# A change to a kernel

A Trainium2 kernel in raw Bass. Each change is traced through the code before it is run; then its result is given, and at the end why.

## The inputs

From the reference program:

~~~python
D_MODEL = 1024
BATCH = 1
SEQ = 2048
DEPTH = 1
DEC_BATCH = 8
DEC_SEQ = 4
PAST_LEN = 16384
PAGE_SIZE = 128
N_META = 16
W_A = D_MODEL // 2
W_B = D_MODEL - W_A
A_HEADS = 8
A_HEAD_DIM = W_A // A_HEADS
CONV_W = 4
RG_C = 8.0
B_HEADS = 4
B_DK = W_B // B_HEADS
B_DV = W_B // B_HEADS
CHUNK = 64
D_FF = 4 * D_MODEL
IN_COLS = 2 * W_A + 4 * W_B
EPS = 1e-6
F_MIN = 1e-30
kernel_name = "hymba_rglru_hgrn2_decoder_step"
_drawn_inputs = setup_inputs
def setup_inputs(seed: int = 0) -> dict:
    key = jax.random.key(seed)
    ks = jax.random.split(key, 24)
    nrm = jax.random.normal
    f32 = jnp.float32
    u_a = jax.random.uniform(ks[13], (DEPTH, W_A), f32, 0.9, 0.999)
    return {
        "x_prompt": nrm(ks[0], (BATCH, SEQ, D_MODEL), f32),
        "x_sample": nrm(ks[1], (DEC_BATCH, DEC_SEQ, D_MODEL), f32),
        "state_rglru_h": 0.5 * nrm(ks[2], (DEPTH, DEC_BATCH, W_A), f32),
        "state_rglru_conv": nrm(ks[3], (DEPTH, DEC_BATCH, CONV_W - 1, W_A), f32),
        "state_hgrn2": 0.3 * nrm(ks[4], (DEPTH, DEC_BATCH, B_HEADS, B_DK, B_DV), f32),
        "meta_tokens": nrm(ks[5], (N_META, D_MODEL), f32),
        "ln_mix": 1.0 + 0.02 * nrm(ks[6], (DEPTH, D_MODEL), f32),
        "w_in": nrm(ks[7], (DEPTH, D_MODEL, IN_COLS), f32) * D_MODEL ** -0.5,
        "conv_w": nrm(ks[8], (DEPTH, CONV_W, W_A), f32) * CONV_W ** -0.5,
        "conv_b": 0.02 * nrm(ks[9], (DEPTH, W_A), f32),
        "w_rg_a": nrm(ks[10], (DEPTH, A_HEADS, A_HEAD_DIM, A_HEAD_DIM), f32) * A_HEAD_DIM ** -0.5,
        "b_rg_a": 0.02 * nrm(ks[11], (DEPTH, A_HEADS, A_HEAD_DIM), f32),
        "w_rg_x": nrm(ks[12], (DEPTH, A_HEADS, A_HEAD_DIM, A_HEAD_DIM), f32) * A_HEAD_DIM ** -0.5,
        "b_rg_x": 0.02 * nrm(ks[14], (DEPTH, A_HEADS, A_HEAD_DIM), f32),
        "rg_lambda": jnp.log(u_a / (1.0 - u_a)),
        "hgrn_lb": 0.5 * nrm(ks[15], (DEPTH, W_B), f32),
        "hgrn_norm": 1.0 + 0.02 * nrm(ks[16], (DEPTH, B_DV), f32),
        "w_out": nrm(ks[17], (DEPTH, D_MODEL, D_MODEL), f32) * D_MODEL ** -0.5,
        "ln_mlp": 1.0 + 0.02 * nrm(ks[18], (DEPTH, D_MODEL), f32),
        "w_up": nrm(ks[19], (DEPTH, D_MODEL, D_FF), f32) * D_MODEL ** -0.5,
        "w_down": nrm(ks[20], (DEPTH, D_FF, D_MODEL), f32) * D_FF ** -0.5,
        "ln_final": 1.0 + 0.02 * nrm(ks[21], (D_MODEL,), f32),
    }
def setup_inputs(seed=0):
    import zlib
    import numpy as np
    out = dict(_drawn_inputs(seed))
    spreads = {}
    factors = {'meta_tokens': 4.618,
     'b_rg_a': 8.0,
     'b_rg_x': 8.0,
     'hgrn_norm': 6.452,
     'ln_mlp': 3.385,
     'ln_final': 2.757}
    for name, (base, spread) in spreads.items():
        noise = np.random.default_rng([zlib.crc32(name.encode()), seed]).standard_normal(out[name].shape)
        drawn = base * np.exp(spread * noise) if base else spread * noise
        out[name] = __import__('jax').numpy.asarray(drawn.astype(out[name].dtype))
    for name, factor in factors.items():
        out[name] = (out[name] * factor).astype(out[name].dtype)
    return out
~~~

## The kernel

This version passes the check below. Parts that the changes do not touch are left out, as marked.

~~~python
from contextlib import ExitStack
import numpy as np
import concourse.bass as bass
from concourse import mybir
F32 = mybir.dt.float32
F32R = mybir.dt.float32r
I32 = mybir.dt.int32
ALU = mybir.AluOpType
ACT = mybir.ActivationFunctionType
P = 128
DM = 1024
KB = DM // P
META, SEQ = 16, 2048
NSEQ, SLEN = 8, 4
NSMP = NSEQ * SLEN
HEADS = 4
CH = 128
LEVELS = 7
DIRECT = 6
TAPS = 4
FF_GROUPS = 4
EPS = 1e-6
F_MIN = 1e-30
QSCALE = float(P) ** -0.5
TH = [1024, META + SEQ - 1024 + NSMP]
NP = [1024, META + SEQ - 1024]
TAIL = NP[1] - 1024
T8 = TAIL + NSMP
TMAX = TH[1]
TILES = [[(0, 512), (512, 512)], [(0, 358), (358, 358), (716, 356)]]
NT = [2, 3]
NCH = 8
BLOCKS = 96
V, G, XA, F, Q = range(5)
GA0, OUT0, MLP0 = 20, 24, 32
OUT_ORDER = [0, 1, 2, 4, 5, 6, 7, 3]
PC = {}
# ... lines 38 to 42 left out
NPARAM = _at
def unit_no(p, blk, t):
    return p * BLOCKS * NT[0] + blk * NT[p] + t
def tile_no(p, t, b):
    return KB * (NT[0] * p + t) + b + 1
def final_no(p, m, t):
    return KB * NT[0] * p + m * NT[p] + t + 1
def sum_no(p, m, t):
    return (KB - 1) * NT[0] * p + (m - 1) * NT[p] + t + 1
def post_no(p, kind, i, t):
    base = p * 16 * NT[0]
    return base + (i * 3 + kind) * NT[p] + t if kind < 3 else base + (12 + i) * NT[p] + t
RG_STEPS = [
# ... lines 56 to 58 left out
]
def rg_at(p, i, name):
    return p * 4 * len(RG_STEPS[0]) + i * len(RG_STEPS[p]) + RG_STEPS[p].index(name) + 1
S_STEPS = [["s0", "s1", "s2", "s3", "s5", "s6", "s7"],
           ["vm", "s0", "s1", "s2", "s3", "s5", "s6", "s7", "smul"]]
def s_at(p, i, name):
    return p * 4 * len(S_STEPS[0]) + i * len(S_STEPS[p]) + S_STEPS[p].index(name) + 1
O_STEPS = 4
PREP_STEPS = 25
PIECES = ["VT", "D"] + [f"L{l}" for l in range(1, 8)] + ["KT", "U", "O", "SS", "S1", "S2", "S3"]
SLOTS = [dict(zip(range(16), PIECES)),
         dict(zip([0, 4, 5, 6, 8, 9, 10, 12, 13, 14, 15, 16, 18, 19, 21, 22], PIECES))]
GATE_SLOT = [16, 24]
SQUARES_AFTER = {1: [0], 2: [1], 3: [2], 4: [3], 5: [4, 5], 6: [6, 7]}
RS_SLOT = [7, 1]
FINAL_SLOTS = {3: ("NF", 0), 4: ("FN", 0), 5: ("FN", 1), **{8 + b: ("FY", b) for b in range(8)}}
# ... lines 75 to 92 left out
                    s += 1
    return out
def aux_uses(p, name):
    if name in ("FN", "FY", "S1", "S2", "S3"):
        return 0
    if name in ("RS", "N2", "NF"):
        return NT[p]
    if name == "GATE":
        return 2 * NT[p]
    if name[0] == "L":
        return 1 + (p == 1 and int(name[1]) <= 4)
    if name == "U":
        return 2 + 3 * p
    return 2 + p
def number_aux():
    at, n, seen = {}, 0, []
    for p in range(2):
        order = [(name, i) for *_, pieces in schedule(p) for name, i in pieces] + [("N2", 0)] + [("NF", 0)] * p
        for name, i in order:
            own = p
            if name == "NF":
                own = len(seen)
                seen.append(name)
            at[(own, name, i)] = n
            n += aux_uses(own, name)
    return at
AUX = number_aux()
def build(nc, ins, outs):
    (xT, wall, par_d, wra_d, wrx_d, h0_d, cs_d, ss_d, ident_d, mask_d, smask_d) = ins
    (y_d, hp_d, cp_d, sp_d, hs_d, csn_d, ssn_d) = outs
    kept_hi = nc.dram_tensor("kept_hi", [BLOCKS, P, DM], F32, kind="Internal").ap()
    kept_lo = nc.dram_tensor("kept_lo", [BLOCKS, P, DM], F32, kind="Internal").ap()
    with ExitStack() as ctx:
        def sb(name, shape, dt=F32, stack=ctx):
            return stack.enter_context(nc.sbuf_tensor(name, shape, dt))
        def sem(name):
            return ctx.enter_context(nc.semaphore(name))
        a_hi = sb("a_hi", [P, KB, TMAX], F32R)
        a_lo = sb("a_lo", [P, KB, TMAX], F32R)
        xy = sb("xy", [P, KB, TMAX])
        w_st = sb("w_st", [P, 2, DM])
# ... lines 134 to 138 left out
        ident = sb("ident", [P, P])
        ones = sb("ones", [P, P])
        par = sb("par", [P, NPARAM])
        eps = sb("eps", [P, 1])
        sp = sb("sp", [P, 4, 4])
        lbv = sb("lbv", [P, 2, 4])
        hprev = sb("hprev", [P, 4])
        xhist = sb("xhist", [P, 4, TAPS - 1])
        w_ra = sb("w_ra", [P, 4, P])
        w_rx = sb("w_rx", [P, 4, P])
        with ExitStack() as r:
# ... lines 150 to 153 left out
            gate = sb("gate", [P, 2, TMAX], stack=r)
            with ExitStack() as r2:
                xs = sb("xs", [P, KB, TMAX], stack=r2)
            v_tok = sb("v_tok", [P, 9, P], stack=r)
            k_tok = sb("k_tok", [P, 9, P], stack=r)
            attn = sb("attn", [P, TMAX], stack=r)
            s_in = sb("s_in", [P, 9, P], stack=r)
            s_smp = sb("s_smp", [P, NSEQ, P], stack=r)
# ... lines 162 to 164 left out
            ea = sb("ea", [P, TMAX], stack=r)
# ... lines 166 to 175 left out
        ge = xc
        sq = [q, k]
        rf = gate[:, 1, :]
        bank = [ctx.enter_context(nc.psum_tensor(f"bank{j}", [P, 512], F32)) for j in range(4)]
        aux = [ctx.enter_context(nc.psum_tensor(f"aux{j}", [P, 512], F32)) for j in range(4)]
        w_in = [sem("w_in0"), sem("w_in1")]
        w_split = sem("w_split")
        w_ready = sem("w_ready")
# ... lines 184 to 187 left out
        aux_done = sem("aux_done")
        aux_free = [sem(f"aux_free{j}") for j in range(4)]
# ... lines 190 to 210 left out
        s_load = sem("s_load")
        s_store = sem("s_store")
        rg_step = sem("rg_step")
        rg_act = sem("rg_act")
        o_inv = sem("o_inv")
        y_hi = sem("y_hi")
        y_ready = sem("y_ready")
        b_act = sem("b_act")
        b_lo_ready = sem("b_lo_ready")
# ... lines 220 to 225 left out
        stored = sem("stored")
        small_out = sem("small_out")
        def evacuated(eng, u):
            eng.wait_ge(bank_free[u % 4], u // 4 + 1)
        def filled(eng, a):
            eng.wait_ge(aux_done, a + 1)
        def drained(eng, a):
            eng.wait_ge(aux_free[a % 4], a // 4 + 1)
        def col(name, j=0):
            return par[:, PC[name] + j:PC[name] + j + 1]
        def norms_before(p, which):
            return 2 * NT[0] * p + which * NT[p]
        def chunk_sets(p):
            return [(0, 4), (4, 4)] + ([(8, 1)] if p else [])
        def span(c, n=1):
            return (CH * c, CH * c + (CH * n if c < NCH else T8))
        def rows(c):
            return CH if c < NCH else T8
        block = ctx.enter_context(nc.Block())
        @block.sync
        def _(sync):
            def load(m, slot):
                sync.dma_start(w_st[:, slot, :], wall[m]).then_inc(w_in[slot], 16)
            def keep(m, slot):
                sync.dma_start(kept_hi[m], w_hi[:, slot, :].bitcast(F32)).then_inc(w_kept[slot], 16)
                sync.dma_start(kept_lo[m], w_lo[:, slot, :].bitcast(F32)).then_inc(w_kept[slot], 16)
# ... lines 252 to 258 left out
            for j in range(2):
                sync.wait_ge(w_ready, BLOCKS - 1 + j)
                keep(BLOCKS - 2 + j, j)
        @block.gpsimd
        def _(pool):
            pool.memset(ones[:, :], 1.0).then_inc(consts, 1)
            pool.memset(eps[:, :], EPS).then_inc(consts, 1)
            pool.memset(hprev[:, :], 0.0).then_inc(consts, 1)
            pool.memset(xhist[:, :, :], 0.0).then_inc(consts, 1)
            pool.memset(state[:, :, :], 0.0).then_inc(consts, 1)
            def split(slot, n):
                pool.wait_ge(w_split, n + 1)
                pool.tensor_tensor(w_lo[:, slot, :], w_st[:, slot, :], w_hi[:, slot, :].bitcast(F32),
                                   ALU.subtract).then_inc(w_ready, 1)
            pool.wait_ge(consts, 1)
            for j in range(2):
                split(j, j)
            pool.wait_ge(w_ready, OUT0)
            with pool.Fori(OUT0 // 2, BLOCKS // 2) as i:
                for j in range(2):
                    split(j, 2 * i + j)
            def reload(m, slot):
                pool.dma_start(w_hi[:, slot, :], kept_hi[m]).then_inc(w_again[slot], 16)
                pool.dma_start(w_lo[:, slot, :], kept_lo[m]).then_inc(w_again[slot], 16)
            for j in range(2):
                pool.wait_ge(w_kept[j], 32 * (BLOCKS // 2))
                pool.wait_ge(unit_done, unit_no(0, BLOCKS + j - 1, 0))
                reload(j, j)
            with pool.Fori(1, BLOCKS // 2) as i:
                for j in range(2):
                    pool.wait_ge(unit_done, 2 * NT[1] * i + unit_no(1, j - 1, 0))
                    reload(2 * i + j, j)
        @block.tensor
        def _(pe):
            def weights(p, blk):
                if p:
                    pe.wait_ge(w_again[blk % 2], 32 * (blk // 2 + 1))
                else:
                    pe.wait_ge(w_ready, blk + 1)
            def half_unit(u, slot, hi, lo, c0, n, korder, half, ready=None, first=0):
                ps = bank[u % 4][:, 0:n]
                for j in range(4 * half, 4 * half + 4):
                    if ready is not None:
                        pe.wait_ge(ready, first + j)
                    kb = korder[j]
                    wh, wl = (w[:, slot, kb * P:(kb + 1) * P] for w in (w_hi, w_lo))
                    xh, xl = hi[:, kb, c0:c0 + n], lo[:, kb, c0:c0 + n]
                    pe.matmul(ps, wh, xh, start=(j == 0), stop=False)
                    pe.matmul(ps, wh, xl, start=False, stop=False)
                    mm = pe.matmul(ps, wl, xh, start=False, stop=(j == 7))
                if half:
                    mm.then_inc(unit_done, 1)
            def open_bank(a):
                if a >= 4:
                    drained(pe, a - 4)
                return aux[a % 4]
            def ones_sum(a, src, c0, n):
                pe.matmul(open_bank(a)[:, 0:n], ones[:, :], src[:, c0:c0 + n], start=True,
                          stop=True).then_inc(aux_done, 1)
            def final_sums(p):
                pe.wait_ge(f_sum, KB * sum(NT[:p + 1]))
                for t, (c0, w) in enumerate(TILES[p]):
                    ones_sum(AUX[(p, "NF", 0)] + t, rf, c0, w)
            def piece(p, name, i):
# ... lines 323 to 372 left out
                elif name == "KT":
                    pe.wait_ge(level, 8 * n + 8)
                    for s, (c, m) in enumerate(chunk_sets(p)):
                        ps = open_bank(a + s)
                        for j in range(m):
                            lo_, hi_ = span(c + j)
                            mm = pe.transpose(ps[0:rows(c), j * P:(j + 1) * P], k[:, lo_:hi_], ident[:, :])
                        mm.then_inc(aux_done, 1)
                elif name == "U":
                    for s in range(len(chunk_sets(p))):
                        drained(pe, AUX[(p, "VT", i)] + s)
                        drained(pe, AUX[(p, "KT", i)] + s)
                    for s, (c, m) in enumerate(chunk_sets(p)):
                        ps = open_bank(a + s)
                        for j in range(m):
                            r_ = CH if c < NCH else TAIL
                            mm = pe.matmul(ps[:, j * P:(j + 1) * P], k_tok[0:r_, c + j, :], v_tok[0:r_, c + j, :],
                                           start=True, stop=True)
                        mm.then_inc(aux_done, 1)
                    if p:
                        pe.wait_ge(s_step, s_at(p, i, "vm"))
                        for s in range(2):
                            pe.matmul(open_bank(a + 3 + s)[:, :], k_tok[0:T8, 8, :], tmp[0:T8, s, :],
                                      start=True, stop=True).then_inc(aux_done, 1)
                elif name == "O":
                    pe.wait_ge(s_step, s_at(p, i, "s7"))
                    for lv in range(DIRECT, LEVELS + 1):
                        drained(pe, AUX[(p, f"L{lv}", i)])
                    if p:
                        drained(pe, AUX[(p, "U", i)] + 1)
                    for s, (c, m) in enumerate(chunk_sets(p)):
                        ps = open_bank(a + s)
                        for j in range(m):
                            lo_, hi_ = span(c + j)
                            out = ps[:, j * P:j * P + rows(c)]
                            if c < NCH:
                                pe.matmul(out, s_in[:, c + j, :], q[:, lo_:hi_], start=True, stop=False)
                                mm = pe.matmul(out, v_tok[:, c + j, :], attn[:, lo_:hi_], start=False, stop=True)
                                continue
                            pe.wait_ge(s_load, 16 * (i + 1))
                            pe.matmul(out, v_tok[0:T8, 8, :], attn[0:T8, lo_:hi_], start=True, stop=False,
                                      skip_group_check=True)
                            pe.matmul(ps[:, 0:TAIL], s_in[:, 8, :], q[:, lo_:lo_ + TAIL], start=False,
                                      stop=False, skip_group_check=True)
                            for b in range(NSEQ):
                                o_ = TAIL + SLEN * b
                                mm = pe.matmul(ps[:, o_:o_ + SLEN], s_smp[:, b, :],
                                               q[:, lo_ + o_:lo_ + o_ + SLEN], start=False,
                                               stop=(b == NSEQ - 1), skip_group_check=True)
                        mm.then_inc(aux_done, 1)
                elif name == "SS":
                    for s, (c, m) in enumerate(chunk_sets(p)):
                        drained(pe, AUX[(p, "O", i)] + s)
                        lo_, hi_ = span(c, m)
                        ones_sum(a + s, q, lo_, hi_ - lo_)
                elif name == "GATE":
                    pe.wait_ge(rg_step, rg_at(p, i, "sc3" if p else "c3"))
                    for t, (c0, w) in enumerate(TILES[p]):
                        for g, wt in enumerate((w_ra, w_rx)):
                            ps = open_bank(a + 2 * t + g)
                            pe.matmul(ps[:, 0:w], wt[:, i, :], xc[:, c0:c0 + w], start=True,
                                      stop=True).then_inc(aux_done, 1)
            def open_unit(u):
                if u >= 4:
                    evacuated(pe, u - 4)
            natural = list(range(KB))
            for p in range(2):
                nt = NT[p]
                for it, blk, t, half, pieces in schedule(p):
# ... lines 442 to 447 left out
                    half_unit(u, blk % 2, a_hi, a_lo, c0, w, natural, half, x_ready if blk == 0 else None,
                              tile_no(p, t, 0))
                    for name, i in pieces:
                        if name not in ("FN", "FY", "S1", "S2", "S3"):
                            piece(p, name, i)
                for m in range(KB):
                    blk = OUT0 + m
# ... lines 455 to 466 left out
                with pe.Fori(0, FF_GROUPS) as g:
                    for stage in range(2):
                        with pe.Fori(0, 2) as qd:
                            for j in range(4):
# ... lines 471 to 473 left out
                                else:
                                    pe.wait_ge(w_ready, 16 * g + 4 * qd + (blk + 1))
                                for t, (c0, w) in enumerate(TILES[p]):
                                    lu = j * nt + t
# ... lines 478 to 486 left out
        def _(act):
            def fn(out, in_, func, **kw):
                return nc.scalar.activation(out, in_, func, **kw)
            act.dma_start(par[:, :], par_d).then_inc(par_in, 16)
            def round_weights(n):
                act.wait_ge(w_in[n % 2], 16 * (n // 2 + 1))
                if n >= 2:
                    act.wait_ge(w_kept[n % 2], 32 * (n // 2))
                    act.wait_ge(unit_done, unit_no(0, n - 1, 0))
                fn(w_hi[:, n % 2, :], w_st[:, n % 2, :], ACT.Copy).then_inc(w_split, 1)
            def round_weights_mlp(g, stage, qd, j):
                n0 = MLP0 + 8 * stage + j
                act.wait_ge(w_in[j % 2], 128 * g + 32 * qd + 16 * (n0 // 2 + 1))
                act.wait_ge(w_kept[j % 2], 256 * g + 64 * qd + 32 * (n0 // 2))
                act.wait_ge(unit_done, 16 * NT[0] * g + 4 * NT[0] * qd + unit_no(0, n0 - 1, 0))
                fn(w_hi[:, j % 2, :], w_st[:, j % 2, :], ACT.Copy).then_inc(w_split, 1)
            def load_x(p, dst, b):
                x0 = TH[0] * p
                act.dma_start(dst[:, b, 0:TH[p]], xT[b, :, x0:x0 + TH[p]]).then_inc(x_in[b], 16)
# ... lines 506 to 511 left out
            def store(p, b, c0, w):
                x0 = TH[0] * p
                act.dma_start(y_d[b, :, x0 + c0:x0 + c0 + w], xy[:, b, c0:c0 + w]).then_inc(stored, 16)
            def input_square(p, b):
                act.wait_ge(x_in[b], 16 * (2 * p + 1))
                if p == 0:
                    act.wait_ge(x_in2[b], 16)
                if b >= 2:
                    act.wait_ge(x_acc, KB * p + b - 1)
                fn(sq[b % 2][:, 0:TH[p]], xs[:, b, 0:TH[p]], ACT.Square).then_inc(x_sq, 1)
            def input_squares(p):
                for b in range(KB):
                    input_square(p, b)
            def load_small(p):
                act.dma_start(mask[:, :], mask_d).then_inc(smp_in, 16)
                if p == 0:
                    return
                act.dma_start(smask[:, :], smask_d).then_inc(smp_in, 16)
                act.dma_start(h0[:, :, :], h0_d).then_inc(smp_in, 16)
                act.dma_start(spad[:, :, :, 0:TAPS - 1], cs_d).then_inc(smp_in, 16)
            def load_state(i):
                act.dma_start(s_smp[:, :, :], ss_d[i]).then_inc(s_load, 16)
            def rms_tiles(p, a, dst):
                for t, (c0, w) in enumerate(TILES[p]):
                    filled(act, a + t)
                    fn(dst[:, c0:c0 + w], aux[(a + t) % 4][:, 0:w], ACT.Sqrt, bias=eps[:, 0:1],
                       scale=1.0 / DM).then_inc(aux_free[(a + t) % 4], 1)
            def piece(p, name, i):
# ... lines 540 to 549 left out
                elif name[0] == "L" and int(name[1]) >= DIRECT:
# ... lines 551 to 553 left out
                    for b in range(nb):
                        s0 = 2 * x * b
                        dst = attn[s0:s0 + x, 0:CH * NCH].rearrange("p (c t) -> p c t", c=NCH)
                        ins = fn(dst[:, :, s0 + x:s0 + 2 * x],
                                 aux[a % 4][s0:s0 + x, 0:x * NCH].rearrange("p (c t) -> p c t", c=NCH), ACT.Copy)
                    ins.then_inc(aux_free[a % 4], 1)
                elif name in ("VT", "KT"):
                    dst = v_tok if name == "VT" else k_tok
# ... lines 562 to 564 left out
                        filled(act, AUX[(p, "U", i - 1)] + aux_uses(p, "U") - 1)
                    if name == "KT":
                        act.wait_ge(rg_step, rg_at(p, i, "scan"))
                    for s, (c, m) in enumerate(chunk_sets(p)):
                        filled(act, a + s)
                        fn(dst[0:rows(c), c:c + m, :],
                           aux[(a + s) % 4][0:rows(c), 0:m * P].rearrange("p (c d) -> p c d", d=P),
                           ACT.Copy).then_inc(aux_free[(a + s) % 4], 1)
                elif name == "O":
                    filled(act, a + len(chunk_sets(p)) - 1)
                    if p and i == 0:
                        act.wait_ge(stored, 16 * KB)
                    for s, (c, m) in enumerate(chunk_sets(p)):
                        lo_, hi_ = span(c, m)
                        ps = aux[(a + s) % 4][:, 0:hi_ - lo_]
                        fn(xy[:, i, lo_:hi_], ps, ACT.Copy)
                        fn(q[:, lo_:hi_], ps, ACT.Square).then_inc(aux_free[(a + s) % 4], 1)
                    if p and i + 1 < HEADS:
                        act.wait_ge(s_step, s_at(p, i, "smul"))
                        load_state(i + 1)
                    if p:
                        for s in (3, 4):
                            drained(act, AUX[(p, "U", i)] + s)
                        act.dma_start(ssn_d[i], tmp[:, :, :]).then_inc(s_store, 16)
                elif name == "SS":
                    act.wait_ge(rg_step, rg_at(p, i, "scan"))
                    for s, (c, m) in enumerate(chunk_sets(p)):
                        lo_, hi_ = span(c, m)
                        filled(act, a + s)
                        fn(ea[:, lo_:hi_], aux[(a + s) % 4][:, 0:hi_ - lo_], ACT.Sqrt, bias=eps[:, 0:1],
                           scale=1.0 / P).then_inc(aux_free[(a + s) % 4], 1)
                elif name == "GATE":
                    if i > 0:
                        act.wait_ge(rg_step, rg_at(p, i - 1, "scan"))
                        filled(act, AUX[(p, "U", i - 1)] + aux_uses(p, "U") - 1)
                    for t, (c0, w) in enumerate(TILES[p]):
                        for g, (dst, b) in enumerate(((ta, "b_ra"), (ig, "b_rx"))):
                            u = a + 2 * t + g
                            filled(act, u)
                            fn(dst[:, c0:c0 + w], aux[u % 4][:, 0:w], ACT.Sigmoid,
                               bias=col(b, i)).then_inc(aux_free[u % 4], 1)
                    for t in range(NT[p]):
                        drained(act, a + 2 * t)
                    act.wait_ge(prep, PREP_STEPS)
                    if i > 0:
                        act.wait_ge(o_inv, O_STEPS * (n - 1) + 3)
                    fn(ea[:, 0:TH[p]], ta[:, 0:TH[p]], ACT.Exp, scale=sp[:, 3, i:i + 1])
                    fn(ta[:, 0:TH[p]], ta[:, 0:TH[p]], ACT.Tanh, scale=sp[:, 2, i:i + 1]).then_inc(rg_act, 1)
                    act.wait_ge(rg_step, rg_at(p, i, "v"))
                    fn(ea[:, 0:TH[p]], ea[:, 0:TH[p]], ACT.Sqrt, scale=-1.0).then_inc(rg_act, 1)
            def unit_fn(p, it, blk, t):
                u = unit_no(p, blk, t)
                c0, w = TILES[p][t]
                kind = blk - 5 * it if it < HEADS else None
                if kind in (G, Q):
                    pn = post_no(p, 0 if kind == G else 2, it, t)
                    evacuated(act, u)
                    if t >= 2:
                        act.wait_ge(post, pn - 1)
                    elif kind == Q:
                        act.wait_ge(post, post_no(p, 0, it, NT[p] - 1) + 1)
                        if p and it > 0:
                            act.wait_ge(s_store, 16 * it)
                    elif it > 0:
                        act.wait_ge(post, post_no(p, 2, it - 1, NT[p] - 1) + 1)
                    elif p:
                        act.wait_ge(f_sum, final_no(0, KB - 1, NT[0] - 1))
                    src = gate[:, it % 2, c0:c0 + w] if kind == G else q[:, c0:c0 + w]
                    fn(tmp[:, t % 2, 0:w], src, ACT.Sigmoid).then_inc(act_fn, 1)
                elif kind == F:
                    evacuated(act, u)
                    if it > 0:
                        filled(act, AUX[(p, "KT", it - 1)] + 1 + p)
                    fn(k[:, c0:c0 + w], f[:, c0:c0 + w], ACT.Sigmoid, scale=-1.0)
                    fn(f[:, c0:c0 + w], f[:, c0:c0 + w], ACT.Sigmoid).then_inc(act_fn, 1)
                elif kind is None:
                    evacuated(act, u)
                    fn(ge[:, c0:c0 + w], ge[:, c0:c0 + w], ACT.Gelu_apprx_tanh).then_inc(act_fn, 1)
# ... lines 643 to 648 left out
            for p in range(2):
                th = TH[p]
                for t, (c0, w) in enumerate(TILES[p]):
                    for b in range(KB):
# ... lines 653 to 656 left out
                        fn(a_hi[:, b, c0:c0 + w], xs[:, b, c0:c0 + w], ACT.Copy,
                           scale=col("ln_mix", b)).then_inc(x_hi, 1)
                if p == 0:
                    input_squares(0)
# ... lines 661 to 667 left out
                for it, blk, t, half, pieces in schedule(p):
# ... lines 669 to 675 left out
                    while started and queue:
                        unit_fn(p, *queue.pop(0))
                    for name, i in pieces:
                        if name not in ("RS", "FN", "S1", "S2", "S3"):
                            piece(p, name, i)
                if p:
                    act.wait_ge(rg_step, rg_at(1, 3, "ncs"))
                    act.dma_start(hs_d, hout[:, :, :]).then_inc(small_out, 16)
                    act.dma_start(csn_d, ncs[:, :, :, :]).then_inc(small_out, 16)
# ... lines 685 to 687 left out
                for t, (c0, w) in enumerate(TILES[p]):
                    for n, b in enumerate(OUT_ORDER):
                        if b < HEADS:
                            act.wait_ge(o_inv, O_STEPS * (4 * p + b) + O_STEPS)
                        else:
                            act.wait_ge(post, post_no(p, 3, b - HEADS, NT[p] - 1) + 1)
                        fn(a_hi[:, b, c0:c0 + w], xy[:, b, c0:c0 + w], ACT.Copy).then_inc(y_hi, 1)
                for n, b in enumerate(OUT_ORDER):
                    act.wait_ge(y_ready, tile_no(p, NT[p] - 1, n))
# ... lines 697 to 700 left out
                for m in range(KB):
                    if m and p == 0:
                        round_weights(OUT0 + m + 1)
                    for t, (c0, w) in enumerate(TILES[p]):
# ... lines 705 to 710 left out
                        else:
                            dst = tmp[:, bu % 2, 0:w]
                            if m * NT[p] + t - 2 >= NT[p]:
                                act.wait_ge(b_sum, sum_no(p, m, t) - 2)
                        fn(dst, xy[:, m, c0:c0 + w], ACT.Square).then_inc(b_act, 1)
                rms_tiles(p, AUX[(p, "N2", 0)], rs)
                nt = NT[p]
                ub = unit_no(p, MLP0, 0) // 4
                def squared_relu(g, qd):
                    for j in range(4):
                        if p == 0:
                            round_weights_mlp(g, 0, qd, j + 1)
                        for t, (c0, w) in enumerate(TILES[p]):
                            lu = j * nt + t
                            act.wait_ge(bank_free[lu % 4], 4 * nt * g + nt * qd + (ub + lu // 4 + 1))
                            z = tmp[:, lu % 2, 0:w]
                            fn(a_hi[:, 4 * qd + j, c0:c0 + w], z, ACT.Square)
                            fn(z, z, ACT.Square).then_inc(h_sq, 1)
# ... lines 729 to 767 left out
        def _(dve):
            tt, ts, stt = dve.tensor_tensor, dve.tensor_scalar, dve.scalar_tensor_tensor
            count = {"prep": 0}
            def prep_step(ins):
                count["prep"] += 1
                ins.then_inc(prep, 1)
                dve.wait_ge(prep, count["prep"])
            def rg(p, i, name, ins):
                ins.then_inc(rg_step, 1)
                dve.wait_ge(rg_step, rg_at(p, i, name))
            def invert_tile(p, a, t, dst):
                c0, w = TILES[p][t]
                drained(dve, a + t)
                dve.reciprocal(dst[:, c0:c0 + w], dst[:, c0:c0 + w]).then_inc(rf_ready if dst is rf else rs_ready, 1)
            def invert(p, which, a):
                for t in range(NT[p]):
                    invert_tile(p, a, t, rs)
                dve.wait_ge(rs_ready, norms_before(p, which) + NT[p])
            def scale_out(p, b, c0, w):
                y = xy[:, b, c0:c0 + w]
                stt(y, y, col("ln_final", b), rf[:, c0:c0 + w], ALU.mult, ALU.mult).then_inc(y_out, 1)
            def add_input_square(p, b):
                th = TH[p]
                dve.wait_ge(x_sq, KB * p + b + 1)
                if b == 0:
                    ins = dve.tensor_copy(rs[:, 0:th], sq[0][:, 0:th])
                else:
                    dve.wait_ge(x_acc, KB * p + b)
                    ins = tt(rs[:, 0:th], rs[:, 0:th], sq[b % 2][:, 0:th], ALU.add)
                ins.then_inc(x_acc, 1)
            def merge(p, head, lv):
                x = 1 << (lv - 1)
                n = TH[p] if lv <= 2 else (NP[p] if lv <= 4 else CH * NCH)
                qv, kv, fv = (b[:, 0:n].rearrange("p (n h x) -> p n h x", h=2, x=x) for b in (q, k, f))
                left, right = fv[:, :, 0, x - 1:x], fv[:, :, 1, x - 1:x]
                shape = [P, n // (2 * x), x]
                tt(qv[:, :, 1, :], qv[:, :, 1, :], left.broadcast_to(shape), ALU.mult)
                tt(kv[:, :, 0, :], kv[:, :, 0, :], right.broadcast_to(shape), ALU.mult).then_inc(spread, 1)
                dve.wait_ge(spread, LEVELS * head + lv)
                return tt(right, right, left, ALU.mult)
# ... lines 808 to 831 left out
            def piece(p, name, i):
# ... lines 833 to 842 left out
                elif name == "D":
# ... lines 844 to 846 left out
                    dve.wait_ge(post, post_no(p, 2, i, NT[p] - 1) + 1)
                    tt(q[:, 0:th], q[:, 0:th], f[:, 0:th], ALU.mult).then_inc(level, 1)
                elif name[0] == "L":
                    lv = int(name[1])
# ... lines 851 to 865 left out
                elif name == "U":
                    dve.wait_ge(level, 8 * n + 8)
                    if i > 0:
                        filled(dve, AUX[(p, "O", i - 1)] + 1 + p)
                    dve.tensor_copy(s_in[:, 0, :], state[:, i, :]).then_inc(s_step, 1)
                    last = NCH + p
                    for c in range(last):
# ... lines 873 to 882 left out
                        if c % 4 == 3 or c == NCH:
                            ins.then_inc(aux_free[u % 4], 1)
                        else:
                            ins.then_inc(s_step, 1)
                    if p:
                        filled(dve, a + 4)
                        dve.wait_ge(s_load, 16 * (i + 1))
                        tot = f[:, NP[1] + SLEN - 1:TH[1]:SLEN].rearrange("p (b o) -> p b o", o=1)
                        new = tmp[:, :, :].rearrange("p a (b d) -> p (a b) d", d=P)
                        tt(new, s_smp[:, :, :], tot.broadcast_to([P, NSEQ, P]), ALU.mult).then_inc(s_step, 1)
                        dve.wait_ge(s_step, s_at(p, i, "smul"))
                        for s in range(2):
                            tt(tmp[:, s, :], tmp[:, s, :], aux[(a + 3 + s) % 4][:, :], ALU.add).then_inc(
                                aux_free[(a + 3 + s) % 4], 1)
                elif name in ("S1", "S2"):
                    lo_, hi_ = (0, 4 * CH) if name == "S1" else (4 * CH, th)
                    for s in ([0] if name == "S1" else range(1, 2 + p)):
                        drained(dve, AUX[(p, "SS", i)] + s)
                    dve.reciprocal(ea[:, lo_:hi_], ea[:, lo_:hi_]).then_inc(o_inv, 1)
                elif name == "S3":
                    dve.wait_ge(o_inv, O_STEPS * n + 2)
                    y = xy[:, i, 0:th]
                    stt(y, y, col("gn"), ea[:, 0:th], ALU.mult, ALU.mult).then_inc(o_inv, 1)
                    dve.wait_ge(o_inv, O_STEPS * n + 3)
                    tt(y, y, gate[:, i % 2, 0:th], ALU.mult).then_inc(o_inv, 1)
                elif name == "GATE":
                    dve.wait_ge(rg_act, 2 * n + 1)
                    T, E, I = ta[:, 0:th], ea[:, 0:th], ig[:, 0:th]
# ... lines 911 to 924 left out
                    if p and i == 0:
                        dve.wait_ge(stored, 16 * KB)
                    rg(p, i, "scan", dve.tensor_tensor_scan(y[:, 0:th], T, I, hprev[:, i:i + 1], ALU.mult, ALU.add))
                    rg(p, i, "hprev", dve.tensor_copy(hprev[:, i:i + 1], y[:, NP[p] - 1:NP[p]]))
# ... lines 929 to 932 left out
            def read_out(p, it, blk, t):
# ... lines 934 to 937 left out
                if kind == V and it > 0:
                    filled(dve, AUX[(p, "VT", it - 1)] + 1 + p)
                if kind == Q and it > 0:
                    filled(dve, AUX[(p, "SS", it - 1)] + 1 + p)
                if p and kind == G and it == 1:
                    dve.wait_ge(y_out, KB)
                if kind is None and blk > GA0:
# ... lines 945 to 953 left out
                dst = {V: v[:, c0:c0 + w], G: gate[:, it % 2, c0:c0 + w], F: f[:, c0:c0 + w], Q: q[:, c0:c0 + w],
                       XA: xpad[:, TAPS - 1 + c0:min(TAPS - 1 + c0 + w, TAPS - 1 + NP[p])], None: ge[:, c0:c0 + w]}[kind]
                tt(dst, ps[:, 0:w], rs[:, c0:c0 + w], ALU.mult).then_inc(bank_free[u % 4], 1)
            def finish_unit(p, it, blk, t):
                c0, w = TILES[p][t]
# ... lines 959 to 985 left out
                def taps(out, src, names):
                    for j, name in enumerate(names):
                        wj = col("conv_w", 4 * i + j)
                        if j == 0:
                            rg(p, i, name, ts(out, src(0), wj, col("conv_b", i), ALU.mult, ALU.add))
                        else:
                            rg(p, i, name, stt(out, src(j), wj, out, ALU.mult, ALU.add))
# ... lines 993 to 1093 left out
                def hidden(g, qd):
                    for j in range(4):
                        for t, (c0, w) in enumerate(TILES[p]):
                            lu = j * nt + t
                            dve.wait_ge(unit_done, 16 * nt * g + 4 * nt * qd + (ub + lu + 1))
                            z = tmp[:, lu % 2, 0:w]
                            stt(z, bank[lu % 4][:, 0:w], 0.0, rs[:, c0:c0 + w], ALU.max,
                                ALU.mult).then_inc(bank_free[lu % 4], 1)
                            dve.wait_ge(h_sq, 8 * nt * g + 4 * nt * qd + (hb + lu + 1))
                            tt(a_lo[:, 4 * qd + j, c0:c0 + w], z, a_hi[:, 4 * qd + j, c0:c0 + w].bitcast(F32),
                               ALU.subtract).then_inc(h_ready, 1)
                def add_residual(g, qd, j, t):
                    c0, w = TILES[p][t]
                    lu = j * nt + t
                    dve.wait_ge(unit_done, 16 * nt * g + 4 * nt * qd + (ub + 8 * nt + lu + 1))
                    x = xy[:, 4 * qd + j, c0:c0 + w]
                    tt(x, x, bank[lu % 4][:, 0:w], ALU.add).then_inc(bank_free[lu % 4], 1)
# ... lines 1111 to 1140 left out
    def blk(w, r0, c0):
        return w[r0:r0 + DM, c0:c0 + P].reshape(KB, P, P).transpose(1, 0, 2).reshape(P, DM)
# ... lines 1143 to 1154 left out
def _masks():
    s = np.arange(P)[:, None]
    out = [(s == np.arange(P)[None, :])]
    j = np.arange(64)[None, :]
    for lv in range(1, LEVELS + 1):
        x = 1 << (lv - 1)
        t = (j // x) * 2 * x + x + j % x
        out.append((s // (2 * x) == t // (2 * x)) & (s % (2 * x) < x))
    return np.concatenate(out, axis=1).astype(np.int32)
def kernel(x_prompt, x_sample, state_rglru_h, state_rglru_conv, state_hgrn2, meta_tokens, ln_mix, w_in, conv_w,
# ... lines 1165 to 1168 left out
    A = np.asarray
    x = np.concatenate([A(meta_tokens), A(x_prompt)[0], A(x_sample).reshape(NSMP, DM)], axis=0)
    cols = lambda a, n: A(a).reshape(n, P).T
    def diagonal(w):
        w = A(w)[0]
        out = np.zeros((P, 4, P), w.dtype)
        for h in range(8):
            r0 = 64 * (h % 2)
            out[r0:r0 + 64, h // 2, r0:r0 + 64] = w[h]
        return out
# ... lines 1179 to 1202 left out
    ins = [nc.dram_tensor(f"in_{n}", a.shape, mybir.dt.from_np(a.dtype), kind="ExternalInput").ap()
           for n, a in arrays.items()]
    outputs = [nc.dram_tensor(f"out_{n}", s, F32, kind="ExternalOutput").ap() for n, s in outs.items()]
# ... lines 1206 to 1218 left out
~~~

## The check

Each version is built for the chip and then run in the instruction-level simulator with its race detector on. The run must end, and the outputs must be finite and agree with the reference within bounds. A version can fail by a data race, a semaphore race, a deadlock, NaN or inf, wrong values, a read of memory that it has not written, or a refusal by the build. The simulator fills memory that was never written with NaN and refuses most reads of bytes that still belong to an earlier tile. The race detector takes semaphore waits and drains, with what follows from them, as order. Queue order serves between TensorE's matmuls and transposes, except in the row-tile case below; on another engine it does not order a compute instruction's write after an earlier compute instruction's read, whatever the distance. It also counts as data races, when nothing orders them, two engines on one PSUM bank and 32-partition quadrant, reads included; two matmuls from different row tiles of one tiling mode into one bank and quadrant; and two Pool instructions in which different Q7 cores both read or both write the same 16 partitions, the cores being counted from each operand's start partition. A wait on an engine's compute instruction covers its earlier compute instructions. Most reads of SBUF or PSUM bytes last written under another tensor's name are refused, padding included.

## Change 1, to the kernel above

~~~diff
--- before.py
+++ after.py
@@ -63,9 +63,8 @@
            ["vm", "s0", "s1", "s2", "s3", "s5", "s6", "s7", "smul"]]
 def s_at(p, i, name):
     return p * 4 * len(S_STEPS[0]) + i * len(S_STEPS[p]) + S_STEPS[p].index(name) + 1
-O_STEPS = 4
 PREP_STEPS = 25
-PIECES = ["VT", "D"] + [f"L{l}" for l in range(1, 8)] + ["KT", "U", "O", "SS", "S1", "S2", "S3"]
+PIECES = ["VT", "D"] + [f"L{l}" for l in range(1, 8)] + ["KT", "U", "O", "R", "N", "OT", "Y"]
 SLOTS = [dict(zip(range(16), PIECES)),
          dict(zip([0, 4, 5, 6, 8, 9, 10, 12, 13, 14, 15, 16, 18, 19, 21, 22], PIECES))]
 GATE_SLOT = [16, 24]
@@ -93,7 +92,7 @@
                     s += 1
     return out
 def aux_uses(p, name):
-    if name in ("FN", "FY", "S1", "S2", "S3"):
+    if name in ("FN", "FY", "R", "N", "Y"):
         return 0
     if name in ("RS", "N2", "NF"):
         return NT[p]
@@ -143,6 +142,7 @@
         sp = sb("sp", [P, 4, 4])
         lbv = sb("lbv", [P, 2, 4])
         hprev = sb("hprev", [P, 4])
+        o_ss = sb("o_ss", [P, 9])
         xhist = sb("xhist", [P, 4, TAPS - 1])
         w_ra = sb("w_ra", [P, 4, P])
         w_rx = sb("w_rx", [P, 4, P])
@@ -176,6 +176,8 @@
         ge = xc
         sq = [q, k]
         rf = gate[:, 1, :]
+        o_tok = s_in
+        q_seq = w_st[:, 0, 0:(NSEQ + 1) * T8].rearrange("p (b t) -> p b t", t=T8)
         bank = [ctx.enter_context(nc.psum_tensor(f"bank{j}", [P, 512], F32)) for j in range(4)]
         aux = [ctx.enter_context(nc.psum_tensor(f"aux{j}", [P, 512], F32)) for j in range(4)]
         w_in = [sem("w_in0"), sem("w_in1")]
@@ -213,6 +215,8 @@
         rg_step = sem("rg_step")
         rg_act = sem("rg_act")
         o_inv = sem("o_inv")
+        o_sums = sem("o_sums")
+        q_spread = sem("q_spread")
         y_hi = sem("y_hi")
         y_ready = sem("y_ready")
         b_act = sem("b_act")
@@ -280,6 +284,8 @@
             def reload(m, slot):
                 pool.dma_start(w_hi[:, slot, :], kept_hi[m]).then_inc(w_again[slot], 16)
                 pool.dma_start(w_lo[:, slot, :], kept_lo[m]).then_inc(w_again[slot], 16)
+            pool.wait_ge(w_ready, BLOCKS)
+            pool.memset(q_seq[:, :, :], 0.0).then_inc(q_spread, 1)
             for j in range(2):
                 pool.wait_ge(w_kept[j], 32 * (BLOCKS // 2))
                 pool.wait_ge(unit_done, unit_no(0, BLOCKS + j - 1, 0))
@@ -400,31 +406,31 @@
                         drained(pe, AUX[(p, f"L{lv}", i)])
                     if p:
                         drained(pe, AUX[(p, "U", i)] + 1)
+                        pe.wait_ge(q_spread, 2 + i)
+                        pe.wait_ge(s_load, 16 * (i + 1))
                     for s, (c, m) in enumerate(chunk_sets(p)):
                         ps = open_bank(a + s)
                         for j in range(m):
                             lo_, hi_ = span(c + j)
-                            out = ps[:, j * P:j * P + rows(c)]
+                            out = ps[0:rows(c), j * P:(j + 1) * P]
                             if c < NCH:
-                                pe.matmul(out, s_in[:, c + j, :], q[:, lo_:hi_], start=True, stop=False)
-                                mm = pe.matmul(out, v_tok[:, c + j, :], attn[:, lo_:hi_], start=False, stop=True)
+                                pe.matmul(out, q[:, lo_:hi_], s_in[:, c + j, :], start=True, stop=False)
+                                mm = pe.matmul(out, attn[:, lo_:hi_], v_tok[:, c + j, :], start=False, stop=True)
                                 continue
-                            pe.wait_ge(s_load, 16 * (i + 1))
-                            pe.matmul(out, v_tok[0:T8, 8, :], attn[0:T8, lo_:hi_], start=True, stop=False,
-                                      skip_group_check=True)
-                            pe.matmul(ps[:, 0:TAIL], s_in[:, 8, :], q[:, lo_:lo_ + TAIL], start=False,
-                                      stop=False, skip_group_check=True)
+                            pe.matmul(out, attn[0:T8, lo_:hi_], v_tok[0:T8, 8, :], start=True, stop=False)
+                            pe.matmul(out, q_seq[:, NSEQ, :], s_in[:, 8, :], start=False, stop=False)
                             for b in range(NSEQ):
-                                o_ = TAIL + SLEN * b
-                                mm = pe.matmul(ps[:, o_:o_ + SLEN], s_smp[:, b, :],
-                                               q[:, lo_ + o_:lo_ + o_ + SLEN], start=False,
-                                               stop=(b == NSEQ - 1), skip_group_check=True)
+                                mm = pe.matmul(out, q_seq[:, b, :], s_smp[:, b, :], start=False,
+                                               stop=(b == NSEQ - 1))
                         mm.then_inc(aux_done, 1)
-                elif name == "SS":
+                elif name == "OT":
                     for s, (c, m) in enumerate(chunk_sets(p)):
                         drained(pe, AUX[(p, "O", i)] + s)
-                        lo_, hi_ = span(c, m)
-                        ones_sum(a + s, q, lo_, hi_ - lo_)
+                        ps = open_bank(a + s)
+                        for j in range(m):
+                            r_ = rows(c)
+                            mm = pe.transpose(ps[:, j * P:j * P + r_], o_tok[0:r_, c + j, :], ident[0:r_, 0:r_])
+                        mm.then_inc(aux_done, 1)
                 elif name == "GATE":
                     pe.wait_ge(rg_step, rg_at(p, i, "sc3" if p else "c3"))
                     for t, (c0, w) in enumerate(TILES[p]):
@@ -448,7 +454,7 @@
                     half_unit(u, blk % 2, a_hi, a_lo, c0, w, natural, half, x_ready if blk == 0 else None,
                               tile_no(p, t, 0))
                     for name, i in pieces:
-                        if name not in ("FN", "FY", "S1", "S2", "S3"):
+                        if name not in ("FN", "FY", "R", "N", "Y"):
                             piece(p, name, i)
                 for m in range(KB):
                     blk = OUT0 + m
@@ -565,20 +571,31 @@
                         filled(act, AUX[(p, "U", i - 1)] + aux_uses(p, "U") - 1)
                     if name == "KT":
                         act.wait_ge(rg_step, rg_at(p, i, "scan"))
+                    if name == "KT" and p:
+                        filled(act, a)
+                        act.wait_ge(q_spread, 1 + i)
+                        lo_ = CH * NCH
+                        flat = w_st[:, 0, TAIL:TAIL + NSEQ * (T8 + SLEN)].rearrange("p (b x) -> p b x", x=T8 + SLEN)
+                        fn(q_seq[:, NSEQ, 0:TAIL], q[:, lo_:lo_ + TAIL], ACT.Copy)
+                        fn(flat[:, :, 0:SLEN], q[:, lo_ + TAIL:lo_ + T8].rearrange("p (b s) -> p b s", s=SLEN),
+                           ACT.Copy).then_inc(q_spread, 1)
                     for s, (c, m) in enumerate(chunk_sets(p)):
                         filled(act, a + s)
                         fn(dst[0:rows(c), c:c + m, :],
                            aux[(a + s) % 4][0:rows(c), 0:m * P].rearrange("p (c d) -> p c d", d=P),
                            ACT.Copy).then_inc(aux_free[(a + s) % 4], 1)
                 elif name == "O":
-                    filled(act, a + len(chunk_sets(p)) - 1)
-                    if p and i == 0:
-                        act.wait_ge(stored, 16 * KB)
+                    drained(act, AUX[(p, "U", i)] + 1 + p)
                     for s, (c, m) in enumerate(chunk_sets(p)):
-                        lo_, hi_ = span(c, m)
-                        ps = aux[(a + s) % 4][:, 0:hi_ - lo_]
-                        fn(xy[:, i, lo_:hi_], ps, ACT.Copy)
-                        fn(q[:, lo_:hi_], ps, ACT.Square).then_inc(aux_free[(a + s) % 4], 1)
+                        filled(act, a + s)
+                        r_ = rows(c)
+                        for j in range(m):
+                            fn(o_tok[0:r_, c + j, :], aux[(a + s) % 4][0:r_, j * P:(j + 1) * P], ACT.Square,
+                               accum_out=o_ss[0:r_, c + j:c + j + 1])
+                    if p:
+                        fn(o_ss[0:T8, 8:9], o_ss[0:T8, 8:9], ACT.Sqrt, bias=eps[0:T8, 0:1], scale=1.0 / P)
+                    fn(o_ss[:, 0:NCH], o_ss[:, 0:NCH], ACT.Sqrt, bias=eps[:, 0:1],
+                       scale=1.0 / P).then_inc(o_sums, 1)
                     if p and i + 1 < HEADS:
                         act.wait_ge(s_step, s_at(p, i, "smul"))
                         load_state(i + 1)
@@ -586,13 +603,15 @@
                         for s in (3, 4):
                             drained(act, AUX[(p, "U", i)] + s)
                         act.dma_start(ssn_d[i], tmp[:, :, :]).then_inc(s_store, 16)
-                elif name == "SS":
-                    act.wait_ge(rg_step, rg_at(p, i, "scan"))
+                elif name == "N":
+                    ao = AUX[(p, "O", i)]
+                    act.wait_ge(o_inv, n + 1)
                     for s, (c, m) in enumerate(chunk_sets(p)):
-                        lo_, hi_ = span(c, m)
-                        filled(act, a + s)
-                        fn(ea[:, lo_:hi_], aux[(a + s) % 4][:, 0:hi_ - lo_], ACT.Sqrt, bias=eps[:, 0:1],
-                           scale=1.0 / P).then_inc(aux_free[(a + s) % 4], 1)
+                        r_ = rows(c)
+                        for j in range(m):
+                            ins = fn(o_tok[0:r_, c + j, :], aux[(ao + s) % 4][0:r_, j * P:(j + 1) * P], ACT.Copy,
+                                     scale=o_ss[0:r_, c + j:c + j + 1])
+                        ins.then_inc(aux_free[(ao + s) % 4], 1)
                 elif name == "GATE":
                     if i > 0:
                         act.wait_ge(rg_step, rg_at(p, i - 1, "scan"))
@@ -606,8 +625,6 @@
                     for t in range(NT[p]):
                         drained(act, a + 2 * t)
                     act.wait_ge(prep, PREP_STEPS)
-                    if i > 0:
-                        act.wait_ge(o_inv, O_STEPS * (n - 1) + 3)
                     fn(ea[:, 0:TH[p]], ta[:, 0:TH[p]], ACT.Exp, scale=sp[:, 3, i:i + 1])
                     fn(ta[:, 0:TH[p]], ta[:, 0:TH[p]], ACT.Tanh, scale=sp[:, 2, i:i + 1]).then_inc(rg_act, 1)
                     act.wait_ge(rg_step, rg_at(p, i, "v"))
@@ -676,7 +693,7 @@
                     while started and queue:
                         unit_fn(p, *queue.pop(0))
                     for name, i in pieces:
-                        if name not in ("RS", "FN", "S1", "S2", "S3"):
+                        if name not in ("RS", "FN", "R", "OT", "Y"):
                             piece(p, name, i)
                 if p:
                     act.wait_ge(rg_step, rg_at(1, 3, "ncs"))
@@ -688,7 +705,8 @@
                 for t, (c0, w) in enumerate(TILES[p]):
                     for n, b in enumerate(OUT_ORDER):
                         if b < HEADS:
-                            act.wait_ge(o_inv, O_STEPS * (4 * p + b) + O_STEPS)
+                            for s in range(2 + p):
+                                drained(act, AUX[(p, "OT", b)] + s)
                         else:
                             act.wait_ge(post, post_no(p, 3, b - HEADS, NT[p] - 1) + 1)
                         fn(a_hi[:, b, c0:c0 + w], xy[:, b, c0:c0 + w], ACT.Copy).then_inc(y_hi, 1)
@@ -866,7 +884,7 @@
                 elif name == "U":
                     dve.wait_ge(level, 8 * n + 8)
                     if i > 0:
-                        filled(dve, AUX[(p, "O", i - 1)] + 1 + p)
+                        filled(dve, AUX[(p, "OT", i - 1)] + 1 + p)
                     dve.tensor_copy(s_in[:, 0, :], state[:, i, :]).then_inc(s_step, 1)
                     last = NCH + p
                     for c in range(last):
@@ -894,17 +912,20 @@
                         for s in range(2):
                             tt(tmp[:, s, :], tmp[:, s, :], aux[(a + 3 + s) % 4][:, :], ALU.add).then_inc(
                                 aux_free[(a + 3 + s) % 4], 1)
-                elif name in ("S1", "S2"):
-                    lo_, hi_ = (0, 4 * CH) if name == "S1" else (4 * CH, th)
-                    for s in ([0] if name == "S1" else range(1, 2 + p)):
-                        drained(dve, AUX[(p, "SS", i)] + s)
-                    dve.reciprocal(ea[:, lo_:hi_], ea[:, lo_:hi_]).then_inc(o_inv, 1)
-                elif name == "S3":
-                    dve.wait_ge(o_inv, O_STEPS * n + 2)
-                    y = xy[:, i, 0:th]
-                    stt(y, y, col("gn"), ea[:, 0:th], ALU.mult, ALU.mult).then_inc(o_inv, 1)
-                    dve.wait_ge(o_inv, O_STEPS * n + 3)
-                    tt(y, y, gate[:, i % 2, 0:th], ALU.mult).then_inc(o_inv, 1)
+                elif name == "R":
+                    dve.wait_ge(o_sums, n + 1)
+                    if p:
+                        dve.reciprocal(o_ss[0:T8, 8:9], o_ss[0:T8, 8:9])
+                    dve.reciprocal(o_ss[:, 0:NCH], o_ss[:, 0:NCH]).then_inc(o_inv, 1)
+                elif name == "Y":
+                    ao = AUX[(p, "OT", i)]
+                    if p and i == 0:
+                        dve.wait_ge(stored, 16 * KB)
+                    for s, (c, m) in enumerate(chunk_sets(p)):
+                        lo_, hi_ = span(c, m)
+                        filled(dve, ao + s)
+                        stt(xy[:, i, lo_:hi_], aux[(ao + s) % 4][:, 0:hi_ - lo_], col("gn"),
+                            gate[:, i % 2, lo_:hi_], ALU.mult, ALU.mult).then_inc(aux_free[(ao + s) % 4], 1)
                 elif name == "GATE":
                     dve.wait_ge(rg_act, 2 * n + 1)
                     T, E, I = ta[:, 0:th], ea[:, 0:th], ig[:, 0:th]
@@ -938,7 +959,7 @@
                 if kind == V and it > 0:
                     filled(dve, AUX[(p, "VT", it - 1)] + 1 + p)
                 if kind == Q and it > 0:
-                    filled(dve, AUX[(p, "SS", it - 1)] + 1 + p)
+                    filled(dve, AUX[(p, "O", it - 1)] + 1 + p)
                 if p and kind == G and it == 1:
                     dve.wait_ge(y_out, KB)
                 if kind is None and blk > GA0:
~~~

### Trace

1. The hunks in order.
 - Constants: `O_STEPS` goes. `PIECES` ends in `"O", "R", "N", "OT", "Y"`, and the slot lists stay 16 long.
 - `aux_uses`: R, N and Y take 0 banks; OT takes 2+p.
 - Buffers: new `o_ss` [128, 9]. `o_tok` is `s_in`. `q_seq` is the first 432 columns of `w_st` slot 0.
 - Semaphores: `o_sums` and `q_spread` are new.
 - Pool: a zero memset of `q_seq`.
 - PE: O now produces token-major output, OT transposes it back, SS goes, and the piece filter changes.
 - ACT: KT spreads q into `q_seq`. O does Squares with `accum_out` and Sqrt. N replaces SS. The GATE wait on `o_inv` goes, and so does the piece filter's old list. The `a_hi` copy waits on OT drains.
 - DVE: U waits for OT(i-1). R and Y replace S1 to S3. The read-out of Q waits for O(i-1).

2. Slots and bank numbers. PIECES holds VT, D, seven L, KT, U, O, R, N, OT, Y = 16 names. On p=1, O is at 16, R at 18, N at 19, OT at 21 and Y at 22. On p=0 they are 11 to 15. OT falls to `return 2 + p`, which matches `chunk_sets`: 2 sets, or 3. N drains O's numbers and Y drains OT's, once per set. The counts close. `schedule` is partly left out, so the exact interleaving is not visible.

3. Can O holding its banks until N deadlock? PE's OT does `drained(pe, AUX[(p, "O", i)] + s)`. ACT's N needs `o_inv` n+1 from R, and R needs `o_sums` n+1 from ACT's O. The chain is O, R, N, OT, Y, and the slots run in that order. No cycle shows in the printed lines.

4. `q_seq` geometry. TAIL = 1040-1024 = 16 and T8 = 48. Nine blocks of 48 make 432 columns. `flat` starts at 16 with pitch 52, so sequence b lands at 16+52b = 48b + (16+4b), which is row block b, token 16+4b. For b=0 that is 16, for b=4 it is 224 = 192+32, and for b=7 it is 380 = 336+44. The last slice ends at 384, and the view ends at 16+416 = 432. Block 8 takes tokens 0 to 15. Every other byte stays zero from the memset, which covers all 432 columns.

5. Is `w_st` still in use at the memset? `pool.wait_ge(w_ready, BLOCKS)` means all 96 splits have finished. Each split followed ACT's rounding through `w_split`, and that followed the load. The p=1 weights reload into `w_hi` and `w_lo` only. The memset raises `q_spread` to 1. ACT waits for 1+i and raises it to 2+i, and PE waits for 2+i: heads 0, 1 and 3 give 2, 3 and 5. Rewriting for head i+1 comes after ACT's `filled` on O(i), whose last matmuls read `q_seq`. Both copies write before the single increment, which covers the earlier one. q itself is final, since PE's KT waits `level` 8n+8 and ACT then does `filled(act, a)`.

6. O on PE. For c<8, `out` is [128,128], `q.T @ s_in` plus `attn.T @ v_tok`, the transpose of the old product. For the tail, `out` is [48,128] with K=48, then ten matmuls over the same region with one start. The zeroed columns make each sequence add only to its own tokens. `s_smp` is guarded by `s_load` 16(i+1), now waited before the loop. Groups in one bank are closed one after another, so a later start does no harm.

7. `o_tok` over `s_in`. ACT's Square writes chunks that PE's O has just read; `filled(act, a + s)` covers that set. DVE's readers in U are covered by `drained(act, AUX[(p, "U", i)] + 1 + p)`, number U+1 or U+2, the last chunk set. DVE's next head writes after `filled` on the last OT bank. N rewrites the same bytes after `o_inv`, which follows `o_sums`, so the squares are complete.

8. `o_ss` within ACT's O. Each Square carries `accum_out=o_ss[0:r_, c + j:c + j + 1]`. It has no `then_inc`. On p=0 the eighth call writes column 7, and the next ACT instruction is `fn(o_ss[:, 0:NCH], o_ss[:, 0:NCH], ACT.Sqrt, ...)`, which reads columns 0 to 7. On p=1 the ninth call writes `o_ss[0:48, 8:9]`, and the next reads exactly that. Is there an ordering event between them? The only semaphore on this path is `o_sums`, raised by the last Sqrt itself. `filled(act, a + s)` sits before the squares and says nothing of them. For set 1 on p=0 it lies between columns 3 and 4, but PE's increment there does not follow from ACT's squares.

9. Could the queue supply that order? ScalarE issues FIFO, but the Trainium skill's VectorE: DVE Perf Modes page reports a ScalarE accumulator output used as the next op's `scale` read stale in every element without a semaphore. Here the accumulator is the input operand instead, with the same missing wait. The kernel treats this hazard elsewhere: ACT's GATE does `drained(act, a + 2 * t)` on its own increments before reading `ta`. Nothing corresponds to it for `o_ss`. This read after write is unordered on every head, first at p=0, head 0.

10. Remaining `o_ss` users. R waits for `o_sums` n+1; its two reciprocals touch disjoint columns, and the last increment covers the first. N's pointer scalars follow `o_inv` n+1. These are ordered.

11. OT and Y. Transposes give [128,128] or [128,48] with `ident[0:48, 0:48]`, legal shapes. Y takes one PSUM input, one SBUF input and a per-partition `gn`, now indexed by channel again. It waits for `stored` on p=1, head 0, before writing `xy`. ACT's `a_hi` copy waits on each OT drain, replacing the old `o_inv` wait.

12. The dropped GATE wait guarded `ea` against S3. SS, S1, S2 and S3 no longer touch `ea`, and `rg_step` "scan" covers the rest. Q's read-out now needs O(i-1) only, since q is no longer a square buffer; O's PE wait on `q_spread` also covers ACT's reads of q.

13. Weighing. Layout, counts, banks and the spread through `w_st` hold up. The one fault found is the Sqrt on `o_ss` right behind the Squares that write it, on ACT, with no semaphore wait. It is met on the first O piece on every schedule, and a detector that takes waits and drains as order is expected to report it as a data race. The remaining doubt is whether the detector takes ACT's queue order for such a read.

Verdict before the run: it fails with a data race (chance of passing: 17 in 100).

### Result

The version failed with a data race.

~~~text
RaceCondition: Single-core race (core 0)
READ(o_ss) without proper synchronization with prior op WRITE(o_ss) which is Activation instruction #83, but this READ is only synchronized with Activation instructions through #82.
Prior Instruction I-7234 : ACT Activation wait:S[aux_done]>=22 out=[dt.float32@s_in_set:[[1152, 128], [1, 128]], dt.float32@o_ss_set:[[9, 128], [1, 1]]] in=[dt.float32@aux1_set:[[512, 128], [1, 128]], 0, 1, 0] func=ActivationFunctionType.Square 
Current Instruction I-7243 : ACT Activation out=[dt.float32@o_ss_set:[[9, 128], [1, 8]]] in=[dt.float32@o_ss_set:[[9, 128], [1, 8]], dt.float32@eps_set:[[1, 128], [1, 1]], 0.0078125, 0] func=ActivationFunctionType.Sqrt  update:S[o_sums]++1
~~~

## Trying a fix

Steps 8 and 9 found this fault: the prior op is a Square with `accum_out` on `o_ss`, Activation #83; the Sqrt reading `o_ss` columns 0 to 7 is ordered only through #82. A repair must signal the last Square and wait before either Sqrt, with R's `o_sums` count adjusted.

~~~diff
--- before.py
+++ after.py
@@ -591,6 +591,8 @@
                         r_ = rows(c)
                         for j in range(m):
-                            fn(o_tok[0:r_, c + j, :], aux[(a + s) % 4][0:r_, j * P:(j + 1) * P], ACT.Square,
-                               accum_out=o_ss[0:r_, c + j:c + j + 1])
+                            ins = fn(o_tok[0:r_, c + j, :], aux[(a + s) % 4][0:r_, j * P:(j + 1) * P], ACT.Square,
+                                     accum_out=o_ss[0:r_, c + j:c + j + 1])
+                    ins.then_inc(o_sums, 1)
+                    act.wait_ge(o_sums, 2 * n + 1)
                     if p:
                         fn(o_ss[0:T8, 8:9], o_ss[0:T8, 8:9], ACT.Sqrt, bias=eps[0:T8, 0:1], scale=1.0 / P)
@@ -914,5 +916,5 @@
                                 aux_free[(a + 3 + s) % 4], 1)
                 elif name == "R":
-                    dve.wait_ge(o_sums, n + 1)
+                    dve.wait_ge(o_sums, 2 * n + 2)
                     if p:
                         dve.reciprocal(o_ss[0:T8, 8:9], o_ss[0:T8, 8:9])
~~~

The last Square's increment covers all earlier Squares, so both Sqrt calls find ordered sums. `o_sums` now rises twice per head: 2n+1 after the Squares, 2n+2 after the Sqrt, which R awaits. The next head's increment follows N, which awaited R through `o_inv`, so no count comes early. The remaining risk is a later fault, at p=1 in `q_seq` or in left-out schedule lines, that the first race hid; the printed lines show none. Chance of passing: 77 in 100.

The patched version passed the check.

The pass confirms that the increment on the last Square and ACT's wait close the reported race, and that no second fault showed in the check; the patched version was not run on a chip. It cures the fault and gives up no part of the change: each Sqrt needs those sums anyway. "A repair must" goes too far: a semaphore of its own would leave R's `n + 1` alone. Its counts take `n` as the head's running number, which left-out lines set, and N's place before the next head's O rests on `schedule`, which is partly left out.

## Why change 1 failed

The deciding rule, from the check's terms and the message, is that ACT's queue order does not complete a write before a later read. Before the change PE's `ones_sum` stood between: Squares raised `aux_free`, SS drained it, and Sqrt read PSUM after `filled`.

A chip may read stale sums too (not run): the measured case of step 9 is a `scale` operand, while the accumulator is here the streamed input, closest at column 7 in the first half and column 8 in the second.

The trace in hindsight. The forecast before the run was right, for the right cause: steps 8 and 9 decided it, and they hold. The result settles the doubt in step 13: the detector does not take ACT's queue order for this read after a write. The patched version keeps the layout, bank, `q_seq` and `ea` changes of steps 2 to 7 and 10 to 12, and it passed with them. Step 3 rested partly on the left-out `schedule`, as step 2 said. The ten matmuls of step 6 include the one with K=48; nine follow it. In step 12, "no longer a square buffer" holds for the O pieces alone: `sq = [q, k]` still puts input squares into `q`.

To carry over. When a change makes an engine other than TensorE read back bytes that it wrote itself, an `accum_out` column or any other output, look for a drain between them, or a wait that follows from the last write, such as one on an increment of the last writer or of a later compute instruction of that engine. A wait on the producer of the writer's input does not serve.
